# A change to a kernel

A Trainium2 kernel in raw Bass. Each change is traced through the code before it is run; then its result is given, and at the end why.

## The inputs

From the reference program:

~~~python
D_MODEL = 1024
BATCH = 1
SEQ = 256
DEPTH = 2
GRID_W = 64
CTX_LEN = 256
D_MIX = D_MODEL
HEAD_DIM = 64
CONV_CH = D_MIX // 4
CONV_K = 3
ATT_HEADS = D_MIX // 2 // HEAD_DIM
ATT_KV_HEADS = 2
ATT_GROUP = ATT_HEADS // ATT_KV_HEADS
WINDOW = 128
BLOCK = 128
GLA_HEADS = D_MIX // 4 // HEAD_DIM
GLA_DK = HEAD_DIM
GLA_DV = HEAD_DIM
GLA_RANK = 16
GLA_NORMALIZER = 16.0
GLA_CHUNK = 32
D_FF = ((8 * D_MODEL + 3 * 256 - 1) // (3 * 256)) * 256
N_MOD = 6
ROPE_BASE = 10000.0
EPS = 1e-6
COL_SIZES = (CONV_CH, CONV_CH, CONV_CH,
             ATT_HEADS * HEAD_DIM, ATT_KV_HEADS * HEAD_DIM, ATT_KV_HEADS * HEAD_DIM,
             GLA_HEADS * GLA_DK, GLA_HEADS * GLA_DK, GLA_HEADS * GLA_DV, GLA_HEADS * GLA_DV,
             2 * GLA_RANK)
N_IN = sum(COL_SIZES)
COL_SPLITS = tuple(int(v) for v in np.cumsum(COL_SIZES)[:-1])
N_MEM = 256
MLSTM_HEADS = 4
MLSTM_HEAD_DIM = D_MODEL // 16
MLSTM_WIDTH = MLSTM_HEADS * MLSTM_HEAD_DIM
MLSTM_CHUNK = 64
MLSTM_CONV = 4
def setup_inputs(seed=0):
    out = dict(first_inputs(seed))
    for name, value in second_inputs(seed + 1).items():
        if name != "x":
            out[name + "_2"] = value
    return out
def setup_inputs(seed=0):
    import zlib
    import numpy as np
    out = dict(_drawn_inputs(seed))
    spreads = {}
    factors = {'attn_sink': 3.886,
     'gla_norm_g': 3.989,
     'mlstm_b_i_2': 51.435,
     'conf_ln_b_2': 3.094,
     'norm_xattn_w_2': 3.54,
     'norm_final_w_2': 8.481,
     'mlstm_norm_w_2': 3.621}
    for name, (base, spread) in spreads.items():
        noise = np.random.default_rng([zlib.crc32(name.encode()), seed]).standard_normal(out[name].shape)
        drawn = base * np.exp(spread * noise) if base else spread * noise
        out[name] = __import__('jax').numpy.asarray(drawn.astype(out[name].dtype))
    for name, factor in factors.items():
        out[name] = (out[name] * factor).astype(out[name].dtype)
    return out
~~~

## The kernel

This version passes the check below. Parts that the changes do not touch are left out, as marked.

~~~python
from contextlib import ExitStack
import numpy as np
import concourse.bass as bass
from concourse import mybir
F32 = mybir.dt.float32
F32R = mybir.dt.float32r
U8 = mybir.dt.uint8
ALU = mybir.AluOpType
ACT = mybir.ActivationFunctionType
AX = mybir.AxisListType
P = 128
D = 1024
KT = D // P
T = 256
TT = T // P
EPS = 1e-6
DEPTH = 2
FF = 2816
FT = FF // P
# ... lines 20 to 26 left out
MOD_PIECES = 6 * D // 256
# ... lines 28 to 33 left out
    at, n = {}, 0
# ... lines 35 to 43 left out
        at[name, 0] = (n, n + width)
# ... lines 45 to 47 left out
CONST = {}
N_CONST = 0
for _name, _w in (("mean", P), ("pair", 2), ("ident", P), ("head_mean", P), ("tri", P), ("tri_r", P), ("ones", P),
# ... lines 51 to 64 left out
def split_place(s):
    kinds = stream_kinds()
    at = [n for n, kind in enumerate(kinds) if kind == "split"]
    return at[s] if s < len(at) else s - len(at) + len(kinds)
def build(nc, A, y_out):
    with ExitStack() as ctx:
        place = {"at": -(-nc.sbuf_base // 32) * 32}
        def sb(name, shape, dt=F32, over=None):
            n = int(np.prod(shape[1:])) * (1 if dt == U8 else 4)
            at = place[over] if over else place["at"]
            if not over:
                place[name] = at
# ... lines 77 to 87 stand in the diff
        ring = sb("ring", [P, SLOTS, PIECE])
        ring_lo = sb("ring_lo", [P, SLOTS, PIECE], F32R, over="ring")
        ring_hi = sb("ring_hi", [P, SPLITS, PIECE], F32R)
        cst = sb("cst", [P, N_CONST])
        vec = sb("vec", [P, N_VEC])
        lvl_mask = sb("lvl_mask", [P, LEVELS, P], U8)
        gate_w = sb("gate_w", [64, DEPTH, 256])
        modT = sb("modT", [P, DEPTH, 48, 2])
        a1 = sb("a1", [P, DEPTH, 2, KT, 2])
        c_in = sb("c_in", [P, KT * 2])
        c_mat = sb("c_mat", [P, KT, 32])
        rows_a = sb("rows_a", [P, 16, 256], over="a_hi")
        sc = sb("sc", [P, 96])
        overflow = sb("overflow", [P, 1], mybir.dt.int32)
        assert place["at"] <= nc.sbuf_usable_end
        psum = ctx.enter_context(nc.psum_tensor("psum", [P, 8, 512], F32))
        bank = [psum[:, i, :] for i in range(8)]
        Zt = Z[:, :].rearrange("p (f n) -> p f n", n=2 * T)
        hflat = hT[:, :, :].rearrange("p a b -> p (a b)")
        mixflat = mixT[:, :, :].rearrange("p a b -> p (a b)")
        def const(name, lo=0, hi=None):
            a, b = CONST[name]
            return cst[:, a + lo:(b if hi is None else a + hi)]
# ... lines 111 to 114 left out
        def sem(name):
            if name not in sems:
                sems[name] = ctx.enter_context(nc.semaphore(name))
            return sems[name]
        def await_next(e, name, n=1):
            k = seen[e.engine, name] = seen.get((e.engine, name), 0) + n
            e.wait_ge(sem(name), k)
# ... lines 122 to 125 left out
        def link(e, ins):
            name = f"own_{str(e.engine).split('.')[-1]}"
            ins.then_inc(sem(name), 1)
            await_next(e, name)
# ... lines 130 to 136 left out
        stream = {"n": 0, "s": 0, "release": False}
        splits, wanted = {}, {}
        LOOP = 2 * FFN_PIECES
        def piece_slot(pe, it=0):
            n, s = stream["n"], stream["s"]
            stream["n"] += 1
            stream["s"] += 1
            pe.wait_ge(sem("piece_split"), s + 1 + it * LOOP)
            return ring_hi[:, s % SPLITS, :], ring_lo[:, n % SLOTS, :]
# ... lines 146 to 150 left out
        def split_ahead(e, who, more=1, it=0, upto=None):
            wanted[who] = wanted.get(who, AHEAD) + more
            end = wanted[who] if upto is None else min(wanted[who], upto)
            for s in range(splits.get(who, 0), end):
                n = split_place(s)
                raw, hi, lo = ring[:, n % SLOTS, :], ring_hi[:, s % SPLITS, :], ring_lo[:, n % SLOTS, :]
                if who == "act":
# ... lines 158 to 160 left out
                    e.activation(hi, raw, ACT.Copy).then_inc(sem("piece_rounded"), 1)
# ... lines 162 to 165 left out
        def mm(pe, *args, last_of=None, **kw):
            ins = pe.matmul(*args, **kw)
            if last_of:
                ins.then_inc(sem(last_of), 1)
            elif stream["release"]:
                ins.then_inc(sem("piece_used"), 1)
                stream["release"] = False
            return ins
# ... lines 174 to 177 left out
        def pe_products(pe, groups, ready, who=None, late=None, at=range(4), inside=lambda k: None, before=lambda g: None):
# ... lines 179 to 181 left out
            def term(g, k):
# ... lines 183 to 185 left out
                for i, (w, a) in enumerate(((hi, 0), (hi, 1), (lo, 0))):
                    last = k == len(terms) - 1 and i == 2
                    mm(pe, bank[at[g % 4]][:, 0:n], stationary(w, a), moving(w, a), start=k == 0 and i == 0, stop=last,
                       last_of=f"product_in_{whose(g, who)}" if last else None)
# ... lines 190 to 212 left out
        def take_products(e, me, groups, who=None, between=lambda g: None, upto=None, at=range(4)):
            for g, (_, rows_, n, evs, held) in enumerate(groups):
# ... lines 215 to 221 left out
                for ev in evs:
                    if ev[0] == "copy":
                        _, out, scale, a, b = ev
# ... lines 225 to 245 left out
        def h(part, k, a, b):
            return (h_lo if part else a_hi)[:, k, a:b]
        def mix(part, k, a, b):
            return (mix_lo if part else a_hi)[:, k, a:b]
        def copy(out, n, scale=1.0):
            return [("copy", out, scale, 0, n)]
        def feature_major(outs, a, b, scale=1.0, rows_=P):
# ... lines 253 to 258 left out
        def token_major(outs, first=0, lo=0, n=256, held="new"):
# ... lines 260 to 267 left out
        def pe_norm(pe, n0, n1):
            for k in range(KT):
                await_next(pe, "squared")
                mm(pe, bank[0][:, n0:n1], const("mean"), hT[:, k, n0:n1], start=k == 0, stop=k == KT - 1,
                   last_of="mean_square" if k == KT - 1 else None)
        def pe_mean(pe, b, tiles, n0, n1, last_of="mean_square"):
            sq = base(pe, "squared")
            for k in tiles:
# ... lines 276 to 279 left out
                mm(pe, bank[b][:, n0:n1], const("mean"), hT[:, k, n0:n1], start=k == tiles[0], stop=k == tiles[-1],
                   last_of=last_of if k == tiles[-1] else None)
            advance(pe, "squared", KT)
        def act_square(act, k, n0, n1, gains=None):
# ... lines 284 to 312 left out
        def act_rms(act, b, n0, n1):
# ... lines 314 to 316 left out
            act.activation(rs, rs, ACT.Exp, scale=-0.5).then_inc(sem("inverse_rms"), 1)
# ... lines 318 to 353 left out
        def dve_later_half(dve, segment, first):
            def step(g):
                if first <= g < first + KT:
                    dve_norm_tile(dve, [segment], g - first)
                if first < g <= first + KT:
                    dve_rest_tile(dve, [segment], g - first - 1, "late_split")
            return step
        rs_last = hT[:, 0, T:2 * T]
        def pe_last_norm(pe, pre):
            for k in range(KT):
                if k % 2 == 0:
                    pe.wait_ge(sem("last_squared"), 4 * (pre == "o") + k // 2 + 1)
                mm(pe, bank[2][:, 0:T], const("mean"), hT[:, k, 0:T], start=k == 0, stop=k == KT - 1,
                   last_of="last_mean" if k == KT - 1 else None)
        def act_last_norm(act, pre):
            act.preload_act_table_set("natural_log")
            for b in range(4):
                act.wait_ge(sem(pre + "_x_added"), N_EXP * 4 + b + 1)
                act.activation(hT[:, 2 * b:2 * b + 2, 0:T], xT[:, 2 * b:2 * b + 2, 0:T], ACT.Square)\
# ... lines 373 to 375 left out
            act.activation(rs_last, rs_last, ACT.Exp, scale=-0.5).then_inc(sem("last_root"), 1)
        def dve_last_norm(dve, pre):
            dve.wait_ge(sem("last_root"), 1 + (pre == "o"))
            for k in range(KT):
                ins = dve.scalar_tensor_tensor(hT[:, k, 0:T], xT[:, k, 0:T], v("final2", 0, k, k + 1), rs_last,
                                               ALU.mult, ALU.mult)
                if k % 4 == 3:
                    ins.then_inc(sem("y_ready"), 1)
        def act_split_mix(act, tiles, n):
            for k in tiles:
                act.activation(a_hi[:, k, 0:n], mixT[:, k, 0:n], ACT.Copy).then_inc(sem("mix_rounded"), 1)
        def dve_split_mix(dve, tiles, n):
            for k in tiles:
                await_next(dve, "mix_rounded")
# ... lines 390 to 409 stand in the diff
            for k in range(KT):
                await_next(pe, ready)
                for f in range(2):
                    for half in range(2):
# ... lines 414 to 437 stand in the diff
                if f < FT:
# ... lines 439 to 450 stand in the diff
                split_ahead(act, "act")
                if j in (FT // 4 + 1, FT // 2 - 1):
                    half = int(j > FT // 4 + 1)
                    for q in range(4 * half, 4 * half + 4):
                        act.wait_ge(sem("down_added"), run * 8 + q + 1)
                        act_square(act, q, off, off + T, gains)
        def dve_ffn(dve, run, off, gains, upto=4, n1=None, between=lambda f: None):
            n1 = off + T if n1 is None else n1
# ... lines 459 to 471 stand in the diff
                if j == FT // 4 + 1:
                    for k in range(1, 4):
                        dve_sum_squares(dve, k, off, n1, k + 1 == upto)
                if j not in (FT // 4, FT // 2 - 1):
                    continue
# ... lines 477 to 483 stand in the diff
            advance(dve, "squared", KT)
        BUF, TURN, MIX = 3, 2, 3
        def s_buf(pair, i, e):
            b = 2 * (i % BUF) + e
            return hflat[:, b * 514:(b + 1) * 514] if pair["sinks"] else hT[:, b, 0:T]
        def pt_buf(pair, j, e):
            b = 2 * (j % 2) + e
# ... lines 491 to 495 left out
        def pe_attention(pe, pairs, between=lambda i: None):
# ... lines 497 to 499 left out
            for i in range(n + MIX):
                if i < n:
# ... lines 502 to 506 left out
                    for j in range(len(p["scores"][0])):
                        for e in range(2):
                            l, r, m = p["scores"][e][j]
                            last = j == len(p["scores"][0]) - 1
                            mm(pe, bank[(6 if p["apart"] else 0) + e][:, 0:m], l, r, start=j == 0, stop=last,
                               last_of=("decays_in" if p["apart"] else "scores") if last else None)
                    if i >= 1 and p["apart"]:
                        pe.wait_ge(sem("scores_read"), s_rd + 2 * i)
                    for e in range(2 if p["apart"] else 0):
                        l, r = p["apart"][e]
                        mm(pe, bank[e][:, 0:p["nk"]], l, r, start=True, stop=True, last_of="scores")
# ... lines 518 to 546 left out
        def act_attention(act, pairs, between=lambda i: None):
            n = len(pairs)
            nm, td, mx, sk = (base(act, x) for x in ("neg_max", "turned", "mixed", "sink_put"))
            for i in range(n + MIX):
                if i < n:
# ... lines 552 to 555 left out
                    for e in range(2):
                        neg = cols(i, NEG_MAX)[:, e:e + 1]
                        if p["apart"]:
                            s = s_buf(p, i, e)[:, 0:p["nk"]]
                            act.activation(s, s, ACT.Exp, bias=neg).then_inc(sem("exps"), 1)
# ... lines 561 to 670 left out
        lr_ones = Zt[0:64, 17, :]
        def lrT(d):
            return Zt[32 * d:32 * d + 16, 17, :]
        def pe_mod_piece(pe, m):
# ... lines 675 to 677 left out
            for k in range(KT):
                q = slice(k % 4 * 32, k % 4 * 32 + 32)
                mm(pe, bank[6 + m % 2][q, 0:256], c_mat[:, k, :], w[:, k * 256:(k + 1) * 256], start=k < 4, stop=k >= 4,
                   last_of="mod_sums" if k == KT - 1 else None)
            stream["release"] = True
# ... lines 683 to 688 left out
        def act_mod_rows(act, m):
            act.wait_ge(sem("mod_sums"), m + 1)
            act.activation(mod_row(m), bank[6 + m % 2][:, 0:256], ACT.Copy).then_inc(sem("mod_rows"), 1)
        def pe_mod_columns(pe, ms):
            pe.wait_ge(sem("mod_rows"), ms.stop)
            for m in ms:
                for j in range(2):
                    mm(pe, bank[7][:, 256 + 4 * m + 2 * j:258 + 4 * m + 2 * j], mod_row(m)[:, j * P:(j + 1) * P],
                       const("pair"), start=True, stop=True, last_of="mod_columns" if m == ms.stop - 1 and j == 1 else None)
        def dve_mod_take(dve, first, n):
            layer, p = divmod(first, MOD_PIECES)
            link(dve, dve.tensor_tensor(modT[:, layer, 2 * p:2 * (p + n), :],
# ... lines 701 to 707 stand in the diff
                    ins = dve.scalar_tensor_tensor(a1[:, layer, i, :, :], modT[:, layer, lo:lo + 8, :], 1.0,
                                                   v(name, layer).unsqueeze(2).to_broadcast([P, KT, 2]),
                                                   ALU.add, ALU.mult)
                    link(dve, ins)
        IN_HEADS = (range(EARLY, EARLY + 12), range(MOD_PIECES + EARLY, MOD_PIECES + EARLY + 4))
        IN_LEVELS = (range(IN_HEADS[0].stop, MOD_PIECES + EARLY), range(IN_HEADS[1].stop, 2 * MOD_PIECES))
        def pe_first(pe):
# ... lines 715 to 723 left out
        def act_first(act):
            act.wait_ge(sem("c_in"), 16)
            act.wait_ge(sem("c_cleared"), 1)
            act.activation(c_mat[:, :, 0:2], c_in[:, :].rearrange("p (k s) -> p k s", s=2), ACT.Silu)\
# ... lines 728 to 777 left out
        def act_in_steps(act, layer):
            def step(g):
                if g in (GATES_IN + 1, GATES_IN + 2):
                    act_log_sigmoid(act, Z[:, 1024 * (g - GATES_IN - 1):1024 * (g - GATES_IN)])
                if g == TURNS + 1:
                    await_next(act, "values_turned")
                    act.activation(tok[:, :].rearrange("p (t n) -> p t n", t=4)[:, :, 0:P],
                                   bank[7].rearrange("p (t n) -> p t n", t=4), ACT.Copy).then_inc(sem("values_taken"), 1)
# ... lines 786 to 822 left out
        HALVES = (slice(0, HD), slice(HD, P))
        def b1_pairs(layer):
            pairs = []
            for s in range(2 if layer == 0 else 1):
                for t in range(4):
                    for q in range(TT):
# ... lines 829 to 836 left out
                        pairs.append(dict(apart=None, nk=nk, mask=mask, init=sinks, sinks=sinks,
# ... lines 838 to 840 left out
                            place=[(r, slice(0, P)) for r in HALVES], out=mixT[:, 2 + t, at]))
# ... lines 842 to 851 left out
        gO = psum[:, 0:2, :].rearrange("p b (u c n) -> p c (b u) n", u=2, c=2)
# ... lines 853 to 857 left out
        def pe_gla_gates(pe, layer):
            for t in range(4):
                for d in range(2):
                    ps = bank[4 + 2 * d + t // 2][:, (t % 2) * 256:(t % 2 + 1) * 256]
                    at = slice(32 * d, 32 * d + 17)
                    mm(pe, ps, lr_ones[at, t * P:(t + 1) * P], gate_w[at, layer, :], start=True, stop=True,
                       last_of="gates" if t % 2 else None)
# ... lines 865 to 891 left out
        def dve_gla_logs(dve):
            for g, t_abs in gate_halves:
                link(dve, dve.tensor_scalar(g, g, 0.0, 1.0 / 16, ALU.min, ALU.mult))
            for g, t_abs in gate_halves:
                await_next(dve, "log1p")
                dve.scalar_tensor_tensor(g, t_abs, -1.0 / 16, g, ALU.mult, ALU.add).then_inc(sem("log_gates"), 1)
# ... lines 898 to 942 left out
        def act_gla_levels(act, layer):
            n = 2 * T if layer == 0 else T
            for l in range(LEVELS):
                for d in range(2):
                    await_next(act, "level_decay")
                    e = gE[d][:, :, 0:n]
                    act.activation(e, e, ACT.Exp).then_inc(sem("level_exp"), 1)
# ... lines 950 to 955 left out
                if l in (3, 4):
                    d = l - 3
                    act.activation(gQ[:, d, :, 0:n], gB[d][:, :, 0:n], ACT.Exp).then_inc(sem("query_exp"), 1)
# ... lines 959 to 966 left out
        def dve_gla_levels(dve, layer):
# ... lines 968 to 1018 left out
            first, end = batch(layer)
            await_next(dve, "mod_columns", len(IN_LEVELS[layer]) // 2 + 1)
            if layer == 0:
                dve_mod_take(dve, first, MOD_PIECES - first)
                first = MOD_PIECES
# ... lines 1024 to 1028 left out
        def pe_gla_out(pe, layer):
# ... lines 1030 to 1044 left out
            def step(b):
                await_next(pe, "keys_copied")
                for j in (2 * b, 2 * b + 1):
                    t = STEPS[j][1]
                    for c in range(2):
                        mm(pe, kv(j)[:, c * P:(c + 1) * P], gKt[:, j, c * P:(c + 1) * P],
                           tok[:, t * 384 + P + c * P:t * 384 + P + (c + 1) * P], start=True, stop=True,
                           last_of="state_step" if j % 2 and c == 1 else None)
# ... lines 1053 to 1061 left out
            first = base(pe, "state_first")
            own = base(pe, "state")
            uses = [(i, d) for i in range(3) for d in range(2) if ORDER[d][i + 1] in outs]
            for i, d in uses:
                t = ORDER[d][i + 1]
                if i == 0:
                    pe.wait_ge(sem("state_first"), first + d + 1)
                else:
                    pe.wait_ge(sem("state"), own + 2 * (i - 1) + d + 1)
                for c in range(2):
                    for r in range(2):
                        rr = slice(r * HD, (r + 1) * HD)
                        last = (i, d) == uses[-1] and c == 1 and r == 1
# ... lines 1075 to 1078 left out
        def act_gla_out(act, layer):
            split_ahead(act, "act", 0)
            for b in range(3):
                await_next(act, "keys_turned")
                act.activation(gKt[:, 2 * b:2 * b + 2, :].rearrange("p j n -> p (j n)"), bank[4 + b][:, :], ACT.Copy)\
                   .then_inc(sem("keys_copied"), 1)
            for d in range(2):
                await_next(act, "state_step")
                act.activation(gS[:, state(d, 0), :, :].rearrange("p c n -> p (c n)"), kv(2 * d), ACT.Copy)\
                   .then_inc(sem("state_first"), 1)
            advance(act, "state_step", 1)
        def dve_gla_out(dve, layer):
            n = 2 * T if layer == 0 else T
            def step(d, i):
                t = ORDER[d][i]
                j = STEPS.index((d, t))
                for c in range(2):
                    ins = dve.scalar_tensor_tensor(gS[:, state(d, i), c, :], gS[:, state(d, i - 1), c, :],
                                                   gD[:, d, t, c:c + 1], kv(j)[:, c * P:(c + 1) * P], ALU.mult, ALU.add)
                link(dve, ins)
                dve.nop().then_inc(sem("state"), 1)
# ... lines 1100 to 1105 left out
            split_ahead(dve, "dve", 1)
            await_next(dve, "state_step")
            for d in range(2):
                step(d, 2)
            dve_split_mix(dve, range(2, 6), n)
        gSq = hflat[:, 0:1024].rearrange("p (c n) -> p c n", c=2)
        gR = hflat[:, 1024:2048].rearrange("p (c n) -> p c n", c=2)
# ... lines 1113 to 1121 stand in the diff
            n = 2 * T if layer == 0 else T
# ... lines 1123 to 1147 stand in the diff
            res = []
            for d in range(KT):
                c = d % per_piece
                w_ = per_piece * P
                terms = [((lambda w, _, k=k, c=c: w[:, k * w_ + c * P:k * w_ + (c + 1) * P]),
                          (lambda _, p, k=k: mix(p, k, 0, n))) for k in tiles]
                evs = [("resid", xT[:, d, s * T:(s + 1) * T], gains(d, s), s * T, (s + 1) * T) for s in range(n // T)]
                res.append((terms, P, n, evs, "new" if c == 0 else "same"))
            return res
        UP = mixT[:, 0:5, :].rearrange("p a b -> p (a b)")[:, 0:4 * 259].rearrange("p (c n) -> p c n", c=4)
# ... lines 1158 to 1161 left out
        BH = Z[:, 18 * 512:18 * 512 + 1536].rearrange("p (h n) -> p h n", h=4)
# ... lines 1163 to 1174 left out
        def z2(i):
            return Zt[:, i, 0:T]
        def b2_groups(layer):
            g = feature_major([z2(8), z2(9)], 0, T)
            g += feature_major([z2(6), z2(7)], 0, T)
# ... lines 1180 to 1201 left out
        def pe_mixer(pe, layer):
            def step(g):
                if g == CONV:
                    w = whole_slot(pe)
                    pe.wait_ge(sem("shifted"), 256 * (layer + 1))
                    for c in range(2):
                        for m in range(8):
                            for q in range(4):
                                at = ((c * 4 + q) * 8 + m) * 32
                                mm(pe, bank[5][32 * q:32 * q + 32, c * T:(c + 1) * T], w[:, at:at + 32],
                                   CPS[:, c, q, 4 * m:4 * m + T], start=m == 0, stop=m == 7,
                                   last_of="conv_sums" if m == 7 and q == 3 else None)
# ... lines 1214 to 1219 left out
                if g == MEANS:
                    await_next(pe, "conv_out", 2)
                    for c in range(2):
                        mm(pe, bank[6][:, 0:T], const("mean"), z2(6 + c), start=c == 0, stop=c == 1,
                           last_of="ln_mean" if c == 1 else None)
                if g == VARS:
                    for c in range(2):
                        await_next(pe, "ln_squared")
                        mm(pe, bank[7][:, 0:T], const("mean"), z2(8 + c), start=c == 0, stop=c == 1,
                           last_of="ln_var" if c == 1 else None)
            return step
        def act_mixer(act, layer):
            def step(g):
# ... lines 1233 to 1241 left out
                if g == MEANS + 1:
                    for c in range(2):
                        await_next(act, "ln_centred")
                        act.activation(z2(8 + c), z2(6 + c), ACT.Square).then_inc(sem("ln_squared"), 1)
                if g == VARS:
                    await_next(act, "ln_var")
                    link(act, act.activation(rms2(0), bank[7][:, 0:T], ACT.Ln, bias=EPS, scale=4.0))
                    act.activation(rms2(0), rms2(0), ACT.Exp, scale=-0.5).then_inc(sem("ln_rms"), 1)
# ... lines 1250 to 1318 left out
        def dve_decay_columns(dve, j):
# ... lines 1320 to 1322 left out
            both = cst[:, CONST["ones"][0]:CONST["strict"][1]]
# ... lines 1324 to 1332 left out
        def fox_pairs():
            pairs = []
            for c in range(4):
                for q in range(TT):
                    nk, at = (q + 1) * P, slice(q * P, (q + 1) * P)
                    pairs.append(dict(apart=None, nk=nk, mask=causal(q), init=[3 * NEG] * 2, sinks=None,
# ... lines 1339 to 1341 left out
                        place=[(r, slice(0, P)) for r in HALVES], out=mixT[:, 4 + c, at]))
            return pairs
        def mlstm_pairs():
            pairs = []
            for c in range(2):
                for q in range(TT):
                    nk, at = (q + 1) * P, slice(q * P, (q + 1) * P)
                    pairs.append(dict(nk=nk, mask=causal(q), init=[FC[:, q, 2 * c + e:2 * c + e + 1] for e in range(2)],
# ... lines 1350 to 1352 left out
                        place=[(r, slice(0, P)) for r in HALVES], out=Zt[:, 6 + c, at]))
# ... lines 1354 to 1366 left out
        def dve_mix_step(dve, layer):
            def step(i):
                if i in (2, 3):
                    dve_split_mix(dve, (i,), T)
                c = (i - 7) // 2
                if i % 2 == 1 and 0 <= c < 4:
                    dve_split_mix(dve, (4 + c,), T)
# ... lines 1374 to 1401 stand in the diff
            for j in range(2):
                g += feature_major([z2(2 * j), z2(2 * j + 1)], 0, T, float(P) ** -0.5)
            for j in range(2):
                g += feature_major([z2(4 + 2 * j), z2(5 + 2 * j)], T, 2 * T)
            for j in range(2):
                g += token_major([tok[:, t * 768 + 256 * j:t * 768 + 256 * (j + 1)] for t in range(2)], 2)
            return g
        def x_pairs():
            return [dict(apart=None, nk=T, mask=const("masks", 128, 384), init=[3 * NEG] * 2, sinks=None,
                         scores=[[(Zt[:, h, q * P:(q + 1) * P], z2(4 + h), T)] for q in range(TT)],
                         v=[[tok[:, t * 768 + h * P:t * 768 + (h + 1) * P] for t in range(2)]] * 2,
                         place=[(slice(0, P), slice(q * P, (q + 1) * P)) for q in range(TT)],
                         out=mixT[:, h, 0:T]) for h in range(4)]
# ... lines 1415 to 1418 left out
        CMP = mixT[:, 0, 0:128].rearrange("p (t i j) -> p t i j", t=2, i=N_EXP)
        EQ = mixT[:, 1, 0:16].rearrange("p (t e) -> p t e", t=2)
# ... lines 1421 to 1423 left out
        y_e = Z[:, 7680:8704]
        silu_b = [Z[:, 8704 + i * 256:8960 + i * 256] for i in range(2)]
        hid_tok = [Z[:, 9216 + i * 256:9472 + i * 256] for i in range(2)]
        place_w = [Z[:, 9728 + i * 256:9984 + i * 256] for i in range(2)]
        select_w = Z[:, 10240:10496].rearrange("p (t n) -> p t n", t=2)
        select = Zr[:, 10496:11008].rearrange("p (t u n) -> p t u n", t=2, u=2)
        g_part = [a_hi[:, 4 * i:4 * i + 4, :].rearrange("p a b -> p (a b)") for i in range(2)]
        g_sums = [psum[:, 6:8, :].rearrange("p a b -> p (a b)"), psum[:, 0:2, :].rearrange("p a b -> p (a b)")]
        def hid_e(f, part):
            return Zr[:, (2 * f + part) * P:(2 * f + part + 1) * P]
# ... lines 1434 to 1475 left out
        def act_router(act):
            await_next(act, "logits_below_max")
            act.activation(EX[:, :, :], EX[:, :, :], ACT.Exp).then_inc(sem("logits_exp"), 1)
# ... lines 1479 to 1484 left out
        def pe_router(pe):
# ... lines 1486 to 1493 left out
            for b, last in ((1, "tri"), (2, "ones")):
                mm(pe, bank[b][:, 0:N_EXP], const("ones"), RK[:, 0, :], start=True, stop=False)
                mm(pe, bank[b][:, 0:N_EXP], const(last), RK[:, 1, :], start=False, stop=True,
                   last_of="choice_counts" if b == 2 else None)
# ... lines 1498 to 1514 left out
        def pe_gather(pe, pre, r, pair):
            pe.wait_ge(sem(pre + "_selected"), r + 1)
            for k in range(KT if pair else 0):
# ... lines 1518 to 1520 left out
                for t in range(2):
                    mm(pe, g_sums[k // 4][:, k % 4 * T:(k % 4 + 1) * T], g_tok[2 + t][:, k * P:(k + 1) * P],
                       select[:, t, :, :].rearrange("p u n -> p (u n)"), start=False, stop=t == 1,
                       last_of=pre + "_gathered" if k % 4 == 3 and t == 1 else None)
# ... lines 1525 to 1527 left out
        def act_gather(act, pre, r, i, pair):
# ... lines 1529 to 1534 left out
            act.activation(place_w[i], bank[3][:, 0:T], ACT.Copy).then_inc(sem(pre + "_gates_placed"), 1)
# ... lines 1536 to 1598 left out
        def act_expert(act, pre, r, i, it, pair):
# ... lines 1600 to 1615 left out
            for j in range(PAIRS):
                if j:
                    split_ahead(act, "act", it=it)
                if j == PAIRS // 2 + 1:
                    act.wait_ge(sem(pre + "_down"), r * 2 + 1)
                    act.activation(y_e[:, 0:512], bank[4], ACT.Copy).then_inc(sem(pre + "_y_copied"), 1)
                    act_gather(act, pre, r + 1, 1 - i, pair + 1 if i == 1 else None)
            act.wait_ge(sem(pre + "_down"), r * 2 + 2)
            act.activation(y_e[:, 512:1024], bank[5], ACT.Copy).then_inc(sem(pre + "_y_copied"), 1)
# ... lines 1625 to 1666 left out
        def act_experts(act, pre, first):
            n0, w0 = splits["act"], wanted["act"]
            for _ in range(2):
                act.nop().then_inc(sem(pre + "_y_copied"), 1)
# ... lines 1671 to 1703 left out
        def act_two_norms(act):
# ... lines 1705 to 1707 left out
            act.activation(rs_two, rs_two, ACT.Exp, scale=-0.5).then_inc(sem("inverse_rms"), 1)
# ... lines 1709 to 1723 left out
        def act_mem_root(act, f):
            if f == MEM_SQUARES:
                act.wait_ge(sem("mem_in"), 16)
            if MEM_SQUARES <= f < MEM_SQUARES + KT:
                k = f - MEM_SQUARES
                act.activation(hT[:, k, T:2 * T], xT[:, k, T:2 * T], ACT.Square).then_inc(sem("mem_squared"), 1)
            if f == MEM_ROOT:
                act.wait_ge(sem("mem_mean"), 1)
                link(act, act.activation(rs_mem, bank[4][:, 0:T], ACT.Ln, bias=EPS))
                act.activation(rs_mem, rs_mem, ACT.Exp, scale=-0.5).then_inc(sem("mem_root"), 1)
                act.preload_act_table_set("silu_and_others")
        def dve_mem_norm(dve, f):
# ... lines 1736 to 1747 left out
            for k in (2 * k, 2 * k + 1) if 0 <= k < KT // 2 else ():
                dve.tensor_tensor(xT[:, k, T:2 * T], xT[:, k, T:2 * T], rs_mem, ALU.mult).then_inc(sem("mem_normed"), 1)
# ... lines 1750 to 1765 left out
        def _(sp):
# ... lines 1767 to 1771 left out
            for n in range(2 * SLOTS):
                if n == 2:
                    sp.dma_start(xT[:, :, 0:T], A["xT"]).then_inc(sem("x_in"), 16)
                    sp.dma_start(xT[:, :, T:2 * T], A["ctxT"]).then_inc(sem("x_in"), 16)
# ... lines 1776 to 1780 left out
                if n == EARLY:
                    sp.dma_start(cst[:, N_FIRST:N_CONST], A["constants"][:, N_FIRST:N_CONST]).then_inc(sem("rest_in"), 16)
                    sp.dma_start(Z[:, 0:LEVELS * P], A["level_masks"]).then_inc(sem("rest_in"), 16)
# ... lines 1784 to 1801 left out
            for half in range(2):
                sp.wait_ge(sem("y_ready"), half + 1)
                tiles = slice(4 * half, 4 * half + 4)
                sp.dma_start(y_out[:, tiles, :], hT[:, tiles, 0:T]).then_inc(sem("y_stored"), 16)
# ... lines 1806 to 1860 left out
        def _(act):
# ... lines 1862 to 1890 left out
            for layer in range(DEPTH):
# ... lines 1892 to 1918 left out
                else:
# ... lines 1920 to 1928 left out
                    act.nop()
        @block.vector
        def _(dve):
            for layer in range(DEPTH):
                n = 2 * T if layer == 0 else T
                if layer == 0:
                    dve_first(dve)
                await_next(dve, "inverse_rms")
                if layer == 0:
                    dve_apply(dve, [b1_segment(0, 0, 0), b1_segment(0, 0, 1)])
                else:
                    dve_apply(dve, [b1_segment(1, 0, 0)])
# ... lines 1941 to 1947 stand in the diff
                phase_end(dve)
                dve_attention(dve, b1_pairs(layer))
                phase_end(dve)
                dve_gla_levels(dve, layer)
                dve_gla_out(dve, layer)
                dve_gla_norm(dve, layer)
                total = dve_sum_residual(n)
                take_products(dve, "dve", out_groups(range(KT), n, gate_gain(layer, 0), 2), "dve", lambda g: total(dve, g),
# ... lines 1956 to 2007 left out
        def _(pool):
            for layer in range(DEPTH):
                pool_sinks(pool, b1_pairs(layer), layer * B1_PHASES // DEPTH + 1)
            pool.dma_start(xT[:, :, T:2 * T], A["memT"]).then_inc(sem("mem_in"), 16)
# ... lines 2012 to 2039 left out
    after = np.where(r[None, :] >= r[:, None], 0.0, NEG)
# ... lines 2041 to 2148 left out
        stream=np.concatenate(pieces, 0), xT=turned(i["x"][0]), ctxT=turned(i["ctx"][0]), memT=turned(i["mem_2"][0]),
# ... lines 2150 to 2159 left out
~~~

## The check

Each version is built for the chip and then run in the instruction-level simulator with its race detector on. The run must end, and the outputs must be finite and agree with the reference within bounds. A version can fail by a data race, a semaphore race, a deadlock, NaN or inf, wrong values, a read of memory that it has not written, or a refusal by the build. The simulator fills memory that was never written with NaN and refuses most reads of bytes that still belong to an earlier tile. The race detector takes semaphore waits and drains, with what follows from them, as order. Queue order serves between TensorE's matmuls and transposes, except in the row-tile case below; on another engine it does not order a compute instruction's write after an earlier compute instruction's read, whatever the distance. It also counts as data races, when nothing orders them, two engines on one PSUM bank and 32-partition quadrant, reads included; two matmuls from different row tiles of one tiling mode into one bank and quadrant; and two Pool instructions in which different Q7 cores both read or both write the same 16 partitions, the cores being counted from each operand's start partition. A wait on an engine's compute instruction covers its earlier compute instructions. Most reads of SBUF or PSUM bytes last written under another tensor's name are refused, padding included.

## Change 1, to the kernel above

~~~diff
--- before.py
+++ after.py
@@ -77,11 +77,12 @@
                 place["at"] += -(-n // 32) * 32
             return nc.alloc_sbuf_tensor_at(name, shape, dt, offset=at)
         xT = sb("xT", [P, KT, 2 * T])
-        hT = sb("hT", [P, KT, 2 * T])
-        h_lo = sb("h_lo", [P, KT, 2 * T], F32R, over="hT")
+        h_parts = sb("h_parts", [P, 2, KT, 2 * T], F32R)
+        a_hi, h_lo = h_parts[:, 0], h_parts[:, 1]
+        place["a_hi"], place["h_lo"] = place["h_parts"], place["h_parts"] + KT * 2 * T * 4
+        hT = sb("hT", [P, KT, 2 * T], over="h_lo")
         mixT = sb("mixT", [P, KT, 2 * T])
         mix_lo = sb("mix_lo", [P, KT, 2 * T], F32R, over="mixT")
-        a_hi = sb("a_hi", [P, KT, 2 * T], F32R)
         Z = sb("Z", [P, FT * 2 * T])
         Zr = sb("Zr", [P, FT * 2 * T], F32R, over="Z")
         tok = sb("tok", [P, 4 * 384])
@@ -390,20 +391,29 @@
                 dve.tensor_tensor(mix_lo[:, k, 0:n], mixT[:, k, 0:n], a_hi[:, k, 0:n].bitcast(F32),
                                   ALU.subtract).then_inc(sem("mix_split"), 1)
         THREE = ((0, 0), (0, 1), (1, 0))
+        def hid_parts(f):
+            return Zr[:, f * 2 * T:(f + 1) * 2 * T]
         def hid(f, part, of=None):
             at = f * 2 * T + part * T
             return (Zr if of is None else of)[:, at:at + T]
         def ups(run):
             return bank[4:8] if run == 1 else bank[0:4]
+        def up_parts(run, f):
+            first = (4 if run == 1 else 0) + 2 * (f % 2)
+            x = psum[:, first:first + 2, :].rearrange("p b (u n) -> p b u n", u=2)
+            return x[:, :, 0, :], x[:, :, 1, :]
+        def up_sums(f):
+            return mixT[:, 2 + f % 2, :].rearrange("p (b n) -> p b n", b=2)
+        def up_rests(f):
+            return mixT[:, 4 + f % 2, :].rearrange("p (b n) -> p b n", b=2)
         def downs(run, half):
             return bank[0:4] if (run == 1) != (half == 1) else bank[4:8]
         def pe_ffn(pe, run, off=0, ready="h_split", between=lambda f: None):
             def up(w, f, half, k):
-                for i, (wp, ap) in enumerate(THREE):
-                    last = k == KT - 1 and i == 2
-                    mm(pe, ups(run)[2 * (f % 2) + half][:, 0:T], w[wp][:, k * 256 + half * P:k * 256 + (half + 1) * P],
-                       h(ap, k, off, off + T), start=k == 0 and i == 0, stop=last,
-                       last_of="up" if last and half else None)
+                out, at, last = ups(run)[2 * (f % 2) + half], slice(k * 256 + half * P, k * 256 + (half + 1) * P), k == KT - 1
+                mm(pe, out, w[0][:, at], h_parts[:, :, k, off:off + T], start=k == 0, stop=False)
+                mm(pe, out[:, 0:T], w[1][:, at], h(0, k, off, off + T), start=False, stop=last,
+                   last_of="up" if last and half else None)
                 if k == KT - 1 and half:
                     stream["release"] = True
             w = [piece_slot(pe), piece_slot(pe)]
@@ -414,24 +424,32 @@
                         up(w[f], f, half, k)
             for f in range(2, FT):
                 w = piece_slot(pe)
-                pe.wait_ge(sem("hidden_full"), run * FT + f - 1)
+                pe.wait_ge(sem("up_summed"), run * FT + f - 1)
                 for half in range(2):
                     for k in range(KT):
                         up(w, f, half, k)
                 between(f)
-            for q in range(2 * FT):
+            def down(w, q, d):
+                half, f = divmod(q, FT)
+                out, at = downs(run, half)[d], slice((q % 4) * 512 + d * P, (q % 4) * 512 + (d + 1) * P)
+                mm(pe, out, w[0][:, at], hid_parts(f), start=f == 0, stop=False)
+                mm(pe, out[:, 0:T], w[1][:, at], hid(f, 0), start=False, stop=f == FT - 1,
+                   last_of="down" if f == FT - 1 else None)
+            for q in range(2 * FT - 4):
                 half, f = divmod(q, FT)
                 if q % 4 == 0:
-                    w = piece_slot(pe, )
+                    w = piece_slot(pe)
                 if half == 0:
                     pe.wait_ge(sem("hidden"), run * FT + f + 1)
                 for d in range(4):
-                    for i, (wp, ap) in enumerate(THREE):
-                        last = f == FT - 1 and i == 2
-                        mm(pe, downs(run, half)[d][:, 0:T], w[wp][:, (q % 4) * 512 + d * P:(q % 4) * 512 + (d + 1) * P],
-                           hid(f, ap), start=f == 0 and i == 0, stop=last, last_of="down" if last else None)
+                    down(w, q, d)
                 if q % 4 == 3:
                     stream["release"] = True
+            w = piece_slot(pe)
+            for d in range(4):
+                for q in range(2 * FT - 4, 2 * FT):
+                    down(w, q, d)
+            stream["release"] = True
         def act_ffn(act, run, off, gains=None, between=lambda f: None):
             act.preload_act_table_set("silu_and_others")
             for f in range(FT + 1):
@@ -439,12 +457,14 @@
                     split_ahead(act, "act")
                     act.wait_ge(sem("up"), run * FT + f + 1)
                     if f >= 2:
-                        act.wait_ge(sem("hidden_full"), run * FT + f - 1)
-                    act.activation(mixT[:, f % 2, 0:T], ups(run)[2 * (f % 2)][:, 0:T], ACT.Silu)\
-                       .then_inc(sem("silu"), 1)
+                        act.wait_ge(sem("up_summed"), run * FT + f - 1)
+                    act.activation(up_rests(f), up_parts(run, f)[1], ACT.Copy).then_inc(sem("up_rest"), 1)
                 if f >= 1:
                     act.wait_ge(sem("hidden_full"), run * FT + f)
                     act.activation(hid(f - 1, 0), hid(f - 1, 1, Z), ACT.Copy).then_inc(sem("hidden_rounded"), 1)
+                if f < FT:
+                    act.wait_ge(sem("up_summed"), run * FT + f + 1)
+                    act.activation(mixT[:, f % 2, 0:T], up_sums(f)[:, 0, :], ACT.Silu).then_inc(sem("silu"), 1)
                 between(f)
             act.preload_act_table_set("natural_log")
             for j in range(FT // 2):
@@ -459,13 +479,16 @@
             for f in range(FT + 1):
                 if f < FT:
                     split_ahead(dve, "dve")
-                    dve.wait_ge(sem("silu"), run * FT + f + 1)
-                    dve.tensor_tensor(hid(f, 1, Z), mixT[:, f % 2, 0:T], ups(run)[2 * (f % 2) + 1][:, 0:T], ALU.mult)\
-                       .then_inc(sem("hidden_full"), 1)
+                    dve.wait_ge(sem("up_rest"), run * FT + f + 1)
+                    dve.tensor_tensor(up_sums(f), up_parts(run, f)[0], up_rests(f), ALU.add)                       .then_inc(sem("up_summed"), 1)
                 if f >= 1:
                     dve.wait_ge(sem("hidden_rounded"), run * FT + f)
                     dve.tensor_tensor(hid(f - 1, 1), hid(f - 1, 1, Z), hid(f - 1, 0).bitcast(F32), ALU.subtract)\
                        .then_inc(sem("hidden"), 1)
+                if f < FT:
+                    dve.wait_ge(sem("silu"), run * FT + f + 1)
+                    dve.tensor_tensor(hid(f, 1, Z), mixT[:, f % 2, 0:T], up_sums(f)[:, 1, :], ALU.mult)\
+                       .then_inc(sem("hidden_full"), 1)
                 between(f)
             for j in range(FT // 2):
                 split_ahead(dve, "dve")
@@ -477,7 +500,9 @@
                 half = int(j > FT // 4)
                 for q in range(4 * half, 4 * half + 4):
                     dve.wait_ge(sem("down"), run * 8 + q + 1)
-                    ps, x = downs(run, half)[q % 4][:, 0:T], xT[:, q, off:off + T]
+                    rest, x = downs(run, half)[q % 4][:, T:2 * T], xT[:, q, off:off + T]
+                    link(dve, dve.scalar_tensor_tensor(x, rest, gains(q), x, ALU.mult, ALU.add))
+                    ps = downs(run, half)[q % 4][:, 0:T]
                     dve.scalar_tensor_tensor(x, ps, gains(q), x, ALU.mult, ALU.add).then_inc(sem("down_added"), 1)
             for k in range(4, upto):
                 dve_sum_squares(dve, k, off, n1, k + 1 == upto)
@@ -701,7 +726,6 @@
                                         bank[7][:, 256 + 4 * first:256 + 4 * (first + n)].rearrange("p (j s) -> p j s", s=2),
                                         v("b_mod", layer, 2 * p, 2 * (p + n)).unsqueeze(2).to_broadcast([P, 2 * n, 2]),
                                         ALU.add))
-            dve.nop().then_inc(sem("mod_taken"), 1)
             for i, name in ((0, "norm1"), (1, "norm2")):
                 lo = 8 + 24 * i
                 if 2 * p <= lo < 2 * (p + n):
@@ -1113,9 +1137,9 @@
         def pe_head_means(pe, layer):
             n = 2 * T if layer == 0 else T
             for c in range(2):
-                await_next(pe, "gla_squared")
+                await_next(pe, "head_squared")
                 mm(pe, bank[5 + c][:, 0:n], const("head_mean"), gSq[:, c, 0:n], start=True, stop=True,
-                   last_of="gla_mean_square")
+                   last_of="head_mean_square")
         def by_tile(x, n):
             return x[:, 0:n].rearrange("p (t n) -> p t n", n=P)
         def act_gla_norm(act, layer):
@@ -1123,25 +1147,25 @@
             act.preload_act_table_set("natural_log")
             await_next(act, "gla_sum")
             for c in range(2):
-                act.activation(by_tile(gSq[:, c, :], n), gO[:, c, 0:n // P, :], ACT.Square).then_inc(sem("gla_squared"), 1)
+                act.activation(by_tile(gSq[:, c, :], n), gO[:, c, 0:n // P, :], ACT.Square).then_inc(sem("head_squared"), 1)
             for c in range(2):
-                await_next(act, "gla_mean_square")
+                await_next(act, "head_mean_square")
                 ins = act.activation(gR[:, c, 0:n], bank[5 + c][:, 0:n], ACT.Ln, bias=EPS)
             link(act, ins)
             for c in range(2):
-                act.activation(gR[:, c, 0:n], gR[:, c, 0:n], ACT.Exp, scale=-0.5).then_inc(sem("gla_rms"), 1)
+                act.activation(gR[:, c, 0:n], gR[:, c, 0:n], ACT.Exp, scale=-0.5).then_inc(sem("head_rms"), 1)
             for c in range(2):
-                await_next(act, "gla_normed")
+                await_next(act, "head_normed")
                 act_split_mix(act, (6 + c,), n)
         def dve_gla_norm(dve, layer):
             n = 2 * T if layer == 0 else T
             for c in range(2):
-                await_next(dve, "gla_rms")
+                await_next(dve, "head_rms")
                 link(dve, dve.scalar_tensor_tensor(by_tile(gR[:, c, :], n), by_tile(gR[:, c, :], n), v("gla_g", layer),
                                                    gO[:, c, 0:n // P, :], ALU.mult, ALU.mult))
                 dve.tensor_tensor(mixT[:, 6 + c, 0:n], gR[:, c, 0:n], Zt[:, 15 + c, 0:n], ALU.mult)\
-                   .then_inc(sem("gla_normed"), 1)
-            await_next(dve, "gla_normed", 2)
+                   .then_inc(sem("head_normed"), 1)
+            await_next(dve, "head_normed", 2)
             dve_split_mix(dve, (6, 7), n)
         OUT_BANKS = (2, 3, 4, 7)
         def out_groups(tiles, n, gains, per_piece):
@@ -1374,28 +1398,28 @@
             return step
         def act_m_square(act, layer, c):
             act.wait_ge(sem("heads_out"), heads_before[layer] + 10 + 2 * c)
-            act.activation(z2(8 + c), z2(6 + c), ACT.Square).then_inc(sem("m_squared"), 1)
+            act.activation(z2(8 + c), z2(6 + c), ACT.Square).then_inc(sem("head_squared"), 1)
         def pe_m_means(pe):
             for c in range(2):
-                await_next(pe, "m_squared")
-                mm(pe, bank[2 + c][:, 0:T], const("head_mean"), z2(8 + c), start=True, stop=True, last_of="m_mean_square")
+                await_next(pe, "head_squared")
+                mm(pe, bank[2 + c][:, 0:T], const("head_mean"), z2(8 + c), start=True, stop=True, last_of="head_mean_square")
         def act_m_norm(act, layer):
             act_m_square(act, layer, 1)
             act.preload_act_table_set("natural_log")
-            await_next(act, "m_mean_square", 2)
+            await_next(act, "head_mean_square", 2)
             both = Zt[:, 12:14, T:2 * T]
             link(act, act.activation(both, psum[:, 2:4, 0:T], ACT.Ln, bias=EPS))
-            act.activation(both, both, ACT.Exp, scale=-0.5).then_inc(sem("m_rms"), 1)
+            act.activation(both, both, ACT.Exp, scale=-0.5).then_inc(sem("head_rms"), 1)
             for c in range(2):
-                await_next(act, "m_normed")
+                await_next(act, "head_normed")
                 act_split_mix(act, (c,), T)
         def dve_m_norm(dve, layer):
-            await_next(dve, "m_rms")
+            await_next(dve, "head_rms")
             for c in range(2):
                 link(dve, dve.scalar_tensor_tensor(z2(6 + c), z2(6 + c), v("m_norm", layer, c, c + 1), rms2(c),
                                                    ALU.mult, ALU.mult))
-                dve.tensor_tensor(mixT[:, c, 0:T], z2(6 + c), z2(4 + c), ALU.mult).then_inc(sem("m_normed"), 1)
-            await_next(dve, "m_normed", 2)
+                dve.tensor_tensor(mixT[:, c, 0:T], z2(6 + c), z2(4 + c), ALU.mult).then_inc(sem("head_normed"), 1)
+            await_next(dve, "head_normed", 2)
             dve_split_mix(dve, (0, 1), T)
         def x_groups(layer):
             g = []
@@ -1941,7 +1965,7 @@
                 if layer == 0:
                     dve.wait_ge(sem("rest_in"), 48)
                     link(dve, dve.tensor_copy(lvl_mask[:, :, :].rearrange("p l n -> p (l n)"), Z[:, 0:LEVELS * P]))
-                dve.memset(lr_ones, 1.0).then_inc(sem("masks_taken"), 1)
+                dve.memset(lr_ones, 1.0)
                 later = dve_later_half(dve, b1_segment(1, 0, 1), 0) if layer else lambda g: None
                 steps = dve_in_steps(dve, layer)
                 take_products(dve, "dve", b1_groups(layer), B1_WHO, lambda g: (later(g), steps(g)), FIRST_SPLITS[layer])
~~~

### Trace

1. Hunks, in order.
- Allocation: `a_hi` and `h_lo` become the two planes of one F32R tensor `h_parts`; `hT` overlays `h_lo`; `rows_a` still overlays `place["a_hi"]`.
- Helpers: `hid_parts` (512 columns of `Zr`), `up_parts` (column halves of two PSUM banks), `up_sums` (`mixT` tiles 2, 3), `up_rests` (`mixT` tiles 4, 5).
- `up`: two matmuls instead of three, the first 512 wide; the bank wait moves from `hidden_full` to `up_summed`.
- `down`: the same two-matmul form; the last piece (q = 40..43) runs with d outermost.
- `act_ffn`: a Copy from PSUM to `up_rests` (`up_rest`); Silu now reads `up_sums`.
- `dve_ffn`: a new add (`up_summed`); the product moves behind the subtraction and reads `up_sums`; a second residual add from columns T:2T.
- `dve_mod_take`: the `mod_taken` increment goes.
- GLA and mLSTM norms: `gla_*` and `m_*` semaphores merge into `head_*`.
- `dve.memset(lr_ones, 1.0)` loses its `masks_taken` increment.

2. Allocation. Before: `hT` 16 KiB plus `a_hi` 16 KiB; after: `h_parts` 2·8·512·4 = 32 KiB, and `hT` has `over=`. The total is unchanged. `place["h_lo"]` lies 16384 bytes in, exactly plane 1. Names: the matmul reads both planes as `h_parts`, and both are written through views of `h_parts`, so writer and reader agree.

3. PSUM flags in `up`. For k = 0, `start=k == 0` writes all 512 columns of one bank: out is [128, 512], the moving operand `h_parts[:, :, k, off:off + T]` is 2 × 256 elements with plane step 4096, inside the 16-bit step. The Trainium skill, "PSUM — Partial Sum Buffer", allows 512 fp32 columns per matmul, and says a matmul without the first flag adds where the bit is set. The second matmul adds lo·hi into 0:T; columns T:2T collect hi·lo. `up_parts` with `(u n)`, u = 2, gives [b, 0:T] and [b, T:2T]; the add forms gate in `up_sums[:, 0]` and up in `up_sums[:, 1]`, as the old bank order had it. All three terms are present. The add has one PSUM input only.

4. Up banks. Run 0: f = 0 uses banks 0, 1; f = 1 banks 2, 3; f = 2 banks 0, 1 again. ACT's Copy waits `up >= f + 1`; DVE's add waits `up_rest >= f + 1`, so the two readers never overlap in a bank. PE at f = 2 waits `up_summed >= 1`, the add of f = 0, which itself followed Copy 0. At f = 21 it waits 20, the add of f = 19: same banks 2, 3. Closed.

5. `up_rests(f)`. Copy f overwrites what add f − 2 read; `act.wait_ge(sem("up_summed"), run * FT + f - 1)` covers it. Safe for f ≥ 2.

6. `up_sums(f)`: does add f overwrite tile 2 + f % 2 while Silu f − 2 or product f − 2 still reads it? ACT order: Copy 0, Silu 0, Copy 1, round 0, Silu 1, Copy 2, round 1, Silu 2. DVE order: add 0, product 0, add 1, subtract 0, product 1, add 2, subtract 1, product 2. Add 2 waits `up_rest >= 3`, Copy 2, which covers the earlier Silu 0. Product 0 is on DVE itself, where queue order does not order the write. But subtract 0 waits `hidden_rounded >= 1`; round 0 waited `hidden_full >= 1`, the completion of product 0. Subtract 0 precedes add 2, so the chain holds. At f = 21: subtract 19 waits `hidden_rounded >= 20`, round 19 waited `hidden_full >= 20`, product 19. Ordered.

7. Silu buffer `mixT[:, f % 2, 0:T]`. The old wait `hidden_full >= f - 1` is gone. Silu f now stands after `act.wait_ge(sem("hidden_full"), run * FT + f)`, which is product f − 1 and covers product f − 2, the last reader. Product f reads `up_sums(f)[:, 1]` after `silu >= f + 1`, and Silu f waited `up_summed >= f + 1`. Both reads follow their writes.

8. Cycle? ACT trip 1: Copy 1 needs `up >= 2`; round 0 needs product 0, which needs Silu 0, issued in trip 0. Silu 1 needs add 1, which needs Copy 1. DVE trip 1: subtract 0 needs round 0. PE f = 2 needs add 0 only. `split_ahead` stays first in each trip. Each run adds 22 to `up_rest` and `up_summed`, matching `run * FT`. No cycle appears.

9. Down. Run 0: half 0 in banks 4..7, half 1 in banks 0..3, the up banks. The first matmul there (q = 22) follows `hidden >= 22`, subtract 21, which covers add 21 and through it Copy 21. `hid_parts(f)` reads hi and lo under `Zr`, written by round f and subtract f, behind `hidden >= f + 1`. Pieces: q = 0, 4, …, 36 take ten, the tail one more: 11 = FT // 2, as before. In the tail f = 18..21, `down` increments at q = 43 for d = 0..3, giving 5..8 in the order DVE expects. DVE reads bank 0 once `down >= 5` while PE writes bank 1 only; `start` is false throughout. Release: `stream["release"] = True` is consumed by the next `mm` without `last_of`, in the same count. The two residual adds on x are joined by `link`.

10. `mixT` tiles 2..5 at f = 0, 1. In runs 0, 2 and 3 their previous readers are the output products reading `mix_lo`, on PE ahead of the up matmuls; Copy 0 waits `up`, which covers them, and add 0 follows Copy 0. Whether a `between(f)` callback uses these tiles cannot be settled in full: the printed `act_mem_root` and `dve_mem_norm` lines use `hT`, `xT`, bank 4 and `rs_mem`, whose definition is left out. Bank 4 is an up bank only in run 1, and was before.

11. Merged semaphores. `await_next` counts per engine, so an engine that awaits a merged semaphore again must have counted each earlier increment of it. `head_squared`: GLA 2 increments, PE awaits 2; mLSTM: c = 1 in `act_m_norm`, PE awaits 2, the c = 0 call is left out. `head_mean_square`: 2 and 2; 2 and `await_next(act, ..., 2)`. `head_rms`: 2 and 2; 1 and 1. `head_normed`: 2 increments, ACT awaits 2 and DVE 2, in both uses. Each semaphore keeps one producing engine, so each wait value is met by one instruction. Counts stay aligned.

12. Removed increments. A surviving wait on `mod_taken` or `masks_taken` would hang; no printed line waits on either, and the diff removes no wait. Lines 683 to 688 and others are left out. The reader of `lr_ones`, `pe_gla_gates`, is called in lines left out; the `link` ahead of the memset orders it after the `lvl_mask` copy out of `Z`.

13. Weighing. No printed line gives a race, a cycle or a wrong term. The riskiest new access is add f overwriting `up_sums(f)` after product f − 2 on the same engine, closed by `dve.wait_ge(sem("hidden_rounded"), run * FT + f)` through ACT's `hidden_full` wait. Remaining doubt sits in left-out lines: waits on the two removed semaphores, other users of `mixT` tiles 2..5, and the order of the memset. The forecast is a pass.

Verdict before the run: it passes the check (chance of passing: 72 in 100).

### Result

The version passed the check. It also gave the right result on a Trainium2 chip.

## Why change 1 passed

A near version read memory that it had not written, or went out of bounds:

~~~text
RuntimeError: Attempt to read data for sbuf tensor h_parts_55 (id: 12) accessed memory that's potentially conflicting with
  - a_hi_52 (line 78, 
~~~

From that version to this one (the hunks that bear on the fault; 4 others are left out):

~~~diff
--- before.py
+++ after.py
@@ -78,10 +78,10 @@
             return nc.alloc_sbuf_tensor_at(name, shape, dt, offset=at)
         xT = sb("xT", [P, KT, 2 * T])
+        h_parts = sb("h_parts", [P, 2, KT, 2 * T], F32R)
+        a_hi, h_lo = h_parts[:, 0], h_parts[:, 1]
+        place["a_hi"], place["h_lo"] = place["h_parts"], place["h_parts"] + KT * 2 * T * 4
+        hT = sb("hT", [P, KT, 2 * T], over="h_lo")
         mixT = sb("mixT", [P, KT, 2 * T])
         mix_lo = sb("mix_lo", [P, KT, 2 * T], F32R, over="mixT")
-        a_hi = sb("a_hi", [P, KT, 2 * T], F32R)
-        hT = sb("hT", [P, KT, 2 * T])
-        h_lo = sb("h_lo", [P, KT, 2 * T], F32R, over="hT")
-        h_parts = sb("h_parts", [P, 2, KT, 2 * T], F32R, over="a_hi")
         Z = sb("Z", [P, FT * 2 * T])
         Zr = sb("Zr", [P, FT * 2 * T], F32R, over="Z")
~~~

The change makes one matmul stream the high and low parts together: `mm(pe, out, w[0][:, at], h_parts[:, :, k, off:off + T], ...)`. That operand must carry one tensor name, while the producers write through `a_hi` and `h_lo`. The rule comes from the check: most reads of bytes last written under another tensor's name are refused. The line `a_hi, h_lo = h_parts[:, 0], h_parts[:, 1]` keeps it right, since both names are views of `h_parts`, so writer and reader agree.

The near version allocated `a_hi` and `h_lo` as tensors of their own and laid `h_parts = sb("h_parts", [P, 2, KT, 2 * T], F32R, over="a_hi")` across them. The message names that pair: a read of `h_parts_55` conflicting with `a_hi_52`. The reading instruction is not named; it is likely the wide matmul in `up`.

In the near version `hT` followed `a_hi` directly, 8·512·4 = 16384 bytes on, so the planes fell on the bytes of `a_hi` and `h_lo`, as here. That refusal concerns names and likely would not have harmed a chip (not run). Overlays under two names remain here (`hT` over `h_lo`, `Zr` over `Z`). In the feed-forward lines `hid_parts(f)` is safe because the rounding Copy and the subtraction rewrite both halves through `Zr` before `pe.wait_ge(sem("hidden"), run * FT + f + 1)` passes.

The trace in hindsight. Step 2 decided it: "both are written through views of `h_parts`, so writer and reader agree", the point on which the near version failed. Steps 4 to 9 closed the bank and buffer reuse with correct counts. One clause of step 9 is false: once `down >= 5`, PE is not held to bank 1 but runs on through banks 1, 2 and 3 with no wait; the tail does not write bank 0 again, so the conclusion stands.

Steps 10, 11 and 12 rested on left-out lines: the `between(f)` callbacks, the `act_m_square` call for c = 0, and any waits on `mod_taken` or `masks_taken`. Step 2's writers of `h_lo` are also left out. The run ended without a race and matched on the chip, so no wait on the removed increments survives, the merged `head_*` counts align, and no conflicting use of `mixT` tiles 2 to 5 or of `lr_ones` was reported.

To carry over. When two buffers are fused into one wider operand, check under which tensor name each byte was last written. Views of the fused tensor satisfy the simulator's name rule where the bytes were last written through them, while most reads through a new tensor laid over separately named ones are refused when the bytes were last written under those names.
